# A change to a kernel

A Trainium2 kernel in Tile. Each change is traced through the code before it is run; then its result is given, and at the end why.

## The inputs

From the reference program:

~~~python
D_MODEL = 1024
BATCH = 1
SEQ = 2048
DEPTH = 1
CTX_LEN = 256
GRID_W = 64
RET_HEADS = 4
RET_DK = 128
RET_DV = 128
RET_CHUNK = 128
RET_W = RET_HEADS * RET_DV
RET_SCALE = RET_DK ** -0.5
ATT_HEADS = 8
ATT_KV_HEADS = 2
ATT_GROUP = ATT_HEADS // ATT_KV_HEADS
ATT_HD = 64
ATT_W = ATT_HEADS * ATT_HD
ATT_SCALE = ATT_HD ** -0.5
Q_BLOCK = 128
MIX_W = RET_W + ATT_W
D_FF = 4 * D_MODEL
ROPE_BASE = 10000.0
EPS = 1e-6
RQ_OFF = 0
RK_OFF = RQ_OFF + RET_HEADS * RET_DK
RV_OFF = RK_OFF + RET_HEADS * RET_DK
RG_OFF = RV_OFF + RET_W
AQ_OFF = RG_OFF + RET_W
AK_OFF = AQ_OFF + ATT_W
AV_OFF = AK_OFF + ATT_KV_HEADS * ATT_HD
D_IN = AV_OFF + ATT_KV_HEADS * ATT_HD
SPLIT_IDX = [RK_OFF, RV_OFF, RG_OFF, AQ_OFF, AK_OFF, AV_OFF]
kernel_name = "hybrid_retention_gqa_dit_layer"
_drawn_inputs = setup_inputs
def setup_inputs(seed: int = 0) -> dict:
    key = jax.random.key(seed)
    ks = jax.random.split(key, 17)
    f32 = jnp.float32
    nrm = lambda k, shape, s: jax.random.normal(k, shape, f32) * s
    base_rate = -(5.0 + jnp.arange(RET_HEADS, dtype=f32)) * np.float32(np.log(2.0))
    return {
        "x": nrm(ks[0], (BATCH, SEQ, D_MODEL), 1.0),
        "c": nrm(ks[1], (BATCH, D_MODEL), 1.0),
        "ctx": nrm(ks[2], (BATCH, CTX_LEN, D_MODEL), 1.0),
        "c_ctx": nrm(ks[3], (D_MODEL,), 1.0),
        "w_mod": nrm(ks[4], (DEPTH, D_MODEL, 6 * D_MODEL), 0.01),
        "b_mod": nrm(ks[5], (DEPTH, 6 * D_MODEL), 0.02),
        "norm1_g": 1.0 + nrm(ks[6], (DEPTH, D_MODEL), 0.02),
        "norm2_g": 1.0 + nrm(ks[7], (DEPTH, D_MODEL), 0.02),
        "w_in": nrm(ks[8], (DEPTH, D_MODEL, D_IN), D_MODEL ** -0.5),
        "w_out": nrm(ks[9], (DEPTH, MIX_W, D_MODEL), MIX_W ** -0.5),
        "ret_log_rate": base_rate[None, None, :] + nrm(ks[10], (DEPTH, 2, RET_HEADS), 0.05),
        "ret_gn_g": 1.0 + nrm(ks[11], (DEPTH, RET_W), 0.02),
        "q_norm_g": 1.0 + nrm(ks[12], (DEPTH, ATT_HD), 0.02),
        "k_norm_g": 1.0 + nrm(ks[13], (DEPTH, ATT_HD), 0.02),
        "w_ff1": nrm(ks[14], (DEPTH, D_MODEL, D_FF), D_MODEL ** -0.5),
        "w_ff2": nrm(ks[15], (DEPTH, D_FF, D_MODEL), D_FF ** -0.5),
        "final_norm_g": 1.0 + nrm(ks[16], (D_MODEL,), 0.02),
    }
def setup_inputs(seed=0):
    import zlib
    import numpy as np
    out = dict(_drawn_inputs(seed))
    spreads = {}
    factors = {'ctx': 4.538,
     'c_ctx': 7.475,
     'norm1_g': 8.0,
     'norm2_g': 8.0,
     'ret_gn_g': 8.0,
     'q_norm_g': 8.0,
     'k_norm_g': 8.0,
     'final_norm_g': 2.86}
    for name, (base, spread) in spreads.items():
        noise = np.random.default_rng([zlib.crc32(name.encode()), seed]).standard_normal(out[name].shape)
        drawn = base * np.exp(spread * noise) if base else spread * noise
        out[name] = jnp.asarray(drawn.astype(out[name].dtype))
    for name, factor in factors.items():
        out[name] = (out[name] * factor).astype(out[name].dtype)
    return out
~~~

## The kernel

This version passes the check below. Parts that the changes do not touch are left out, as marked.

~~~python
import math
from contextlib import ExitStack
import numpy as np
import concourse.bass as bass
import concourse.tile as tile
from concourse import mybir
from concourse._compat import with_exitstack
from concourse.masks import make_identity
F32 = mybir.dt.float32
F32R = mybir.dt.float32r
F16 = mybir.dt.float16
BF16 = mybir.dt.bfloat16
# ... lines 13 to 16 left out
PSUM = bass.MemoryType.PSUM
DRAM = bass.MemoryType.DRAM
P = 128
D = 1024
KT = D // P
# ... lines 22 to 43 left out
def layer_kernel(ctx: ExitStack, tc: tile.TileContext, a: dict, out: bass.AP):
# ... lines 45 to 47 left out
    dram = ctx.enter_context(tc.tile_pool(name="dram", bufs=1, space=DRAM))
    ident = const.tile([P, P], F32, name="ident")
    make_identity(nc, ident)
    def split(hi, lo, src, eng=None):
        nc.scalar.activation(hi, src, AF.Copy)
        (eng or nc.vector).tensor_tensor(lo, src, f32(hi), op=ALU.subtract)
    def split16(hi, lo, src, eng=None):
        nc.scalar.activation(hi, src, AF.Copy)
        (eng or nc.vector).tensor_tensor(lo, src, hi, op=ALU.subtract)
    half = const.tile([P, 8], F32, name="half")
    nc.gpsimd.memset(half, -0.5)
    def rsqrt(pool, src, n, scale, tag):
        v, y = (pool.tile([P, 8], F32, name=f"r{x}_{tag}", tag=f"r{x}")[:, :n] for x in "vy")
        nc.gpsimd.tensor_scalar(v, src, scale, EPS, op0=ALU.mult, op1=ALU.add)
# ... lines 62 to 73 left out
    vm_d = dram.tile([P], F32, name="vm", tag="vm")
    sm_d = dram.tile([P, 6], F32, name="smd", tag="smd")
# ... lines 76 to 104 left out
    class Group:
# ... lines 106 to 108 left out
        def load(self, pool=None, tag="qr", bufs=4):
# ... lines 110 to 140 left out
        def turn(self):
            self.m = psS.tile([P, 4, P], F32, name="mp", tag="mp")
            for h in range(4):
                nc.tensor.transpose(self.m[:, h], self.mt[:, h], ident)
        def rows(self):
            nc.scalar.activation(self.qr[64:, 1], self.m[64:], AF.Copy, scale=1 / ROW)
# ... lines 147 to 155 left out
        def exp(self, kt):
            if kt % 2 == 0:
                self.p[kt // 2] = pp.tile([P, 2, 512], F32, name="p32", tag="p32")
            nc.scalar.activation(self.p[kt // 2][:, kt % 2], self.s.pop(kt), AF.Exp, scale=HD**-0.5)
# ... lines 160 to 162 left out
        def low(self, j, i=None):
            if i in (None, 0):
                self.lo[j] = pp.tile([P, 2, 512], F16, name="plo", tag="plo")
            lo, p, hi = self.lo[j], self.p[j], self.hi[j]
            if i is None:
                nc.gpsimd.tensor_tensor(lo, p, hi, op=ALU.subtract)
            else:
                nc.vector.tensor_tensor(lo[:, i], p[:, i], hi[:, i], op=ALU.subtract)
# ... lines 171 to 200 left out
    with ExitStack() as st, tc.manual_schedule():
# ... lines 202 to 207 left out
        sm = st.enter_context(tc.tile_pool(name="sm", bufs=3, reuse_waits="tile"))
        one = st.enter_context(tc.tile_pool(name="one", bufs=1, reuse_waits="tile"))
        psM = st.enter_context(tc.tile_pool(name="psM", bufs=1, space=PSUM, reuse_waits="tile"))
        psT = st.enter_context(tc.tile_pool(name="psT", bufs=2, space=PSUM, reuse_waits="tile"))
        psO = st.enter_context(tc.tile_pool(name="psO", bufs=5, space=PSUM, reuse_waits="tile"))
# ... lines 213 to 219 left out
        n1 = one.tile([P, KT], F32, name="n1")
        n2 = one.tile([P, KT], F32, name="n2")
        def columns(b, n, ps):
            q = b.shape[0]
            for j in range(n):
                nc.tensor.transpose(ps[:, j, :q], b[:, j * P : (j + 1) * P], ident[:q, :q])
            return ps[:, :n, :q].rearrange("p j (i c r) -> p j i c r", c=2, r=16)[:, :, :, :, 0]
# ... lines 227 to 229 left out
        PARTS = ("hi", "evac", "turned", "low", "vec", "pool", "root", "aux", "turn", "load", "store")
        def do(s, part, fn, *args):
            steps.setdefault((s, part), []).append((fn, args))
# ... lines 233 to 237 left out
        class Modulation:
# ... lines 239 to 242 left out
            def bias(self):
                nc.gpsimd.memset(self.b[64:], 0.0)
                for i in range(2):
                    c = i * D + self.q * self.W
                    src = a["b_mod"][0, c : c + self.W]
                    nc.scalar.dma_start(self.b[32 * i : 32 * i + 32], src.partition_broadcast(32))
            def load(self, k):
                w = self.w[k] = raw("wst").rearrange("p r (i n) -> p r i n", i=2)
                for r in range(2):
                    rows = a["w_mod"][0, (k + r) * P : (k + r + 1) * P, : 2 * D]
                    src = rows.rearrange("p (i n) -> p i n", i=2)[:, :, self.q * self.W : (self.q + 1) * self.W]
                    nc.sync.dma_start(w[:, r], src)
            def product(self, k):
                if k == 0:
                    self.ps = psM.tile([P, 512], F32, name="mps", tag="mps")
                w = self.w.pop(k)
                for r in range(2):
                    for i in range(2):
                        j = 2 * r + i
                        ps, c = self.ps[32 * j : 32 * j + 32, : self.W], cst[:, k + r].rearrange("p a b -> p (a b)")
                        mm(ps, c, w[:, r, i], start=k == 0, stop=k == KT - 2)
            def end(self):
                nc.vector.tensor_tensor(self.b, self.ps[:, : self.W], self.b, op=ALU.add)
            def shift_and_scale(self):
                f = slice(2 * self.q, 2 * self.q + 2)
                scale = sm.tile([P, 2, 2], F32, name="sc", tag="sc")
                ps = columns(self.b, 2, psT.tile([P, 4, P], F32, name="psx", tag="psx"))
                for i, to in enumerate((s1[:, :, f].rearrange("p c j -> p j c"), scale)):
                    nc.vector.tensor_reduce(to, ps[:, :, i::2].rearrange("p j e c -> p j c e"), axis=AX.X, op=ALU.add)
                n = bc(n1[:, f].unsqueeze(2), [P, 2, 2])
                to = a1[:, :, f].rearrange("p c j -> p j c")
                nc.vector.scalar_tensor_tensor(to, scale, 1.0, n, op0=ALU.add, op1=ALU.mult)
        def later_rows(j, use, at):
            x = {}
            def load(i, k):
# ... lines 278 to 288 left out
                    else:
                        nc.vector.scalar_tensor_tensor(acc, w[:, r], c, acc, op0=ALU.mult, op1=ALU.add)
            def bias(i):
                if i == 0:
                    x["b"] = op.tile([P, 512], F32, name="mrow", tag="mrow", bufs=1)
                src = a["b_mod"][0, (j + i) * 512 : (j + i + 1) * 512]
                nc.sync.dma_start(x["b"][32 * i : 32 * i + 32], src.partition_broadcast(32))
            def sums(i):
                if i == 0:
                    x["ps"] = psM.tile([P, 512], F32, name="mps", tag="mps")
                mm(x["ps"][32 * i : 32 * i + 32], ones, x["acc", i], start=True, stop=True)
            def end():
                b = x["b"]
                nc.vector.tensor_tensor(b[:64], x["ps"][:64], b[:64], op=ALU.add)
            for i in range(2):
                for k in range(0, KT, 2):
# ... lines 305 to 315 stand in the diff
                    for j in range(2):
                        row = x["b"][32 * j : 32 * j + 1, :]
                        nc.sync.dma_start(gate_d[r][j * 512 : (j + 1) * 512].unsqueeze(0), row)
                do(s, "store", store)
            return use
# ... lines 321 to 327 stand in the diff
        def shift2(ps):
            nc.vector.tensor_copy(s2.rearrange("p (i j) -> p j i", i=2), ps[:, :, :, 0])
        def scale2(ps):
            a, n = (x.rearrange("p (i j) -> p j i", i=2) for x in (a2, n2))
            nc.vector.scalar_tensor_tensor(a, ps[:, :, :, 0], 1.0, n, op0=ALU.add, op1=ALU.mult)
        GROUPS = [[("c", 0), ("c", 1)] + [("l", i) for i in range(4)]]
        GROUPS += [[("l", i) for i in range(4, 10)], [("l", i) for i in range(10, 16)]]
        class Rows:
            def __init__(self, tiles, k):
                self.tiles, self.k, self.x = tiles, k, {}
            def load(self, n):
                kind, i = self.tiles[n]
                x = self.x[n] = xp.tile([P, D], F32, name=f"x_{kind}{i}", tag="x", bufs=6)
                src = a["ctx"] if kind == "c" else a["x"]
                nc.sync.dma_start(x, src[0, i * P : (i + 1) * P, :])
            def square(self, n):
                if n % self.k == 0:
                    self.ss = sm.tile([P, self.k], F32, name="ss", tag=f"ss{self.k}", bufs=2)
                junk = tp.tile([P, D], BF16, name="junk", tag="junk", bufs=1)
                m = n % self.k
                nc.scalar.activation(junk, self.x[n], AF.Square, accum_out=self.ss[:, m : m + 1])
            def root(self):
                v, self.r = (sm.tile([P, self.k], F32, name=f"x{x}", tag=f"x{x}{self.k}", bufs=2) for x in "vy")
                nc.gpsimd.tensor_scalar(v, self.ss, 1.0 / D, EPS, op0=ALU.mult, op1=ALU.add)
                nc.gpsimd.tensor_tensor(self.r, v, half[:, : self.k], op=ALU.pow)
            def norm(self, n):
                m = n % self.k
                nc.vector.tensor_scalar_mul(self.x[n], self.x[n], self.r[:, m : m + 1])
        class Part:
            def __init__(self, kind, x, h, k, n):
                self.c, self.x, self.k, self.n = 1 if kind == "c" else 0, x, k, n
                self.f = slice(k, k + n)
                self.hi, self.lo = (v[:, self.f] for v in h)
            def turn(self):
                self.ps = psT.tile([P, 4, P], F32, name="psx", tag="psx")[:, : self.n]
                for j in range(self.n):
                    k = self.k + j
                    nc.tensor.transpose(self.ps[:, j], self.x[:, k * P : (k + 1) * P], ident)
            def scale(self):
                self.t = self.x[:, self.k * P : (self.k + self.n) * P].rearrange("p (j t) -> p j t", j=self.n)
                m = bc(a1[:, self.c, self.f].unsqueeze(2), [P, self.n, P])
                nc.vector.tensor_tensor(self.t, self.ps, m, op=ALU.mult)
            def shift(self):
                m = bc(s1[:, self.c, self.f].unsqueeze(2), [P, self.n, P])
                nc.gpsimd.tensor_tensor(self.t, self.t, m, op=ALU.add)
            def high(self):
                nc.scalar.activation(self.hi, self.t, AF.Copy)
            def low(self):
                nc.vector.tensor_tensor(self.lo, self.t, f32(self.hi), op=ALU.subtract)
        def new_h(kind, i):
            return [hp.tile([P, KT, P], F32R, name=f"h{v}_{kind}{i}", tag=f"h{v}") for v in ("hi", "lo")]
        class Weight:
# ... lines 380 to 385 left out
            def high(self, k):
                self.w[k] = [
                    wp.tile([P, 2, 512], F32R, name=f"w{v}", tag=f"w{v}")[:, :, : self.width] for v in ("hi", "lo")
                ]
                nc.scalar.activation(self.w[k][0], self.raw[k], AF.Copy)
            def low(self, k):
                hi, lo = self.w[k]
                nc.vector.tensor_tensor(lo, self.raw.pop(k), f32(hi), op=ALU.subtract)
# ... lines 394 to 409 left out
        def rope(s, x, dst, src, c, sn, h, d, scale=None):
# ... lines 411 to 423 left out
            def add():
                y = dst()
                nc.vector.tensor_tensor(y, x["t1"], x["t2"], op=ALU.add)
                if scale:
                    nc.vector.tensor_tensor(y, y, scale(), op=ALU.mult)
            do(s, "vec", views)
            do(s, "pool", cross)
            do(s + 1, "vec", add)
        def head_norm(s, x, h, tag):
            def square():
                x["sq"] = tp.tile([P, 512], F32, name="sq", tag="sq")[:, : h * HD]
                nc.scalar.activation(x["sq"], x["ps"][:, : h * HD], AF.Square)
# ... lines 436 to 439 left out
            def root():
                x["r"] = rsqrt(sm, x["ss"], h, 1.0 / HD, tag)
            do(s, "evac", square)
            do(s + 1, "vec", total)
            do(s + 1, "root", root)
        def att_tables(s, x, i):
            def load():
# ... lines 447 to 452 left out
            do(s - 1, "load", load)
            do(s + 1, "root", make)
        def new(tag, name, bufs):
            return op.tile([P, 512], F32, name=name, tag=tag, bufs=bufs)
        def post(s, col, kind, i, x):
            row = i if kind == "c" else i + NC
            def evac(func=AF.Copy, scale=1.0, width=512):
                x["x"] = new("xs", "xs", 3)
                nc.scalar.activation(x["x"][:, :width], x["ps"][:, :width], func, scale=scale)
# ... lines 462 to 466 left out
            def turn():
                x["pt"] = psT.tile([P, 4, P], F32, name="psx", tag="psx")
                for h in range(4):
                    nc.tensor.transpose(x["pt"][:, h], x["y"][:, h * P : (h + 1) * P], ident)
            if col in (C_RQ, C_RK):
                do(s + 1, "evac", evac, AF.Copy, RSC if col == C_RK else 1.0)
                if kind == "c":
                    do(s + 2, "store", lambda: nc.sync.dma_start(rk_d[row], x["x"]))
                    return
                def load():
                    x["tb"] = op.tile([P, 2, P], F32, name="rtb", tag="rtb", bufs=3)
                    nc.sync.dma_start(x["tb"], a["ret_cs"][i * P : (i + 1) * P])
                do(s, "load", load)
# ... lines 480 to 489 left out
                if col == C_RK:
                    do(s + 4, "store", lambda: nc.sync.dma_start(rk_d[row], x["y"]))
# ... lines 492 to 496 left out
                do(late, "turn", turn)
                do(late + 1, "turned", turned)
                do(late + 2, "store", lambda: nc.sync.dma_start(dst.rearrange("p (h t) -> p h t", h=H), x["z"]))
            elif col == C_RV:
                do(s + 1, "evac", evac)
                do(s + 2, "store", lambda: nc.sync.dma_start(rv_d[row], x["x"]))
            elif col == C_RG:
# ... lines 504 to 511 left out
                do(s + 3, "vec", greatest)
                do(s + 3, "store", lambda: nc.sync.dma_start(rg_d[i], x["y"]))
            elif col == C_AQ:
# ... lines 515 to 528 left out
                do(s + 4, "turn", turn)
                def high():
                    x["z"] = op.tile([P, 2, 4, P], F16, name="qhl", tag="zs")
                    nc.scalar.activation(x["z"][:, 0], x["pt"], AF.Copy)
                def low():
                    nc.vector.tensor_tensor(x["z"][:, 1], x["pt"], x["z"][:, 0], op=ALU.subtract)
                do(s + 5, "turned", high)
                do(s + 5, "vec", low)
                do(s + 6, "store", lambda: nc.sync.dma_start(aq_d[i], x["z"]))
            else:
                do(s + 1, "evac", evac, AF.Copy, 1.0, 256)
                src = lambda: x["x"][:, 128:256].rearrange("p (g d) -> p g d", g=2)
                do(s + 2, "store", lambda: nc.sync.dma_start(av_d[:, :, row], src()))
# ... lines 542 to 546 left out
                if kind == "c":
# ... lines 548 to 551 left out
                    do(
                        s + 3,
                        "vec",
# ... lines 555 to 569 left out
                def high():
                    x["kh"] = op.tile([P, 2, HD], F16, name="kh", tag="kh")
                    nc.scalar.activation(x["kh"], x["kn"][:, :, 0], AF.Copy)
                def low():
                    nc.vector.tensor_tensor(x["kn"][:, :, 1], x["kn"][:, :, 0], x["kh"], op=ALU.subtract)
# ... lines 575 to 578 left out
                do(s + 4, "hi", high)
                do(s + 5, "low", low)
                do(s + 6, "turn", turn_k)
                do(s + 7, "vec", lambda: nc.vector.tensor_copy(ks[:, :, row * P : (row + 1) * P], x["pt"][:, :2]))
        def value_parts(s):
            x = {}
            def load():
                nc.vector.memset(wv[:, :, :, HD : HD + 1], 1.0)
                for i in range(3):
                    x[i] = xp.tile([P, 2, 6, HD], F32, name="vn", tag="x", bufs=6)
                    nc.sync.dma_start(x[i], av_d[:, :, 6 * i : 6 * i + 6])
            def greatest():
                w = xp.tile([P, P + 8], F32, name="vma", tag="x", bufs=6)
                x["m"], m, x["s"], x["e"] = w[:, :P], w[:, P : P + 4], w[:, P + 4 : P + 5], w[:, P + 5 : P + 6]
                for i in range(3):
                    v = x[i].rearrange("p g k d -> p (g k d)")
                    nc.vector.tensor_reduce(
                        m[:, i : i + 1], v, axis=AX.X, op=ALU.max, apply_absolute_value=True
# ... lines 597 to 604 stand in the diff
                nc.vector.tensor_reduce(e, x["m"], axis=AX.X, op=ALU.max)
                nc.vector.tensor_scalar_max(e, e, 1e-30)
                nc.vector.tensor_single_scalar(e.bitcast(I32), e.bitcast(I32), 0x7F800000, op=ALU.bitwise_and)
                nc.vector.reciprocal(x["s"], e)
                nc.vector.tensor_scalar_mul(x["s"], x["s"], 8192.0)
                nc.vector.tensor_scalar_mul(inv, e, 2.0**-13)
            def scaled(i):
                nc.vector.tensor_scalar_mul(x[i], x[i], x["s"])
            def high(i):
                nc.scalar.activation(wv[:, :, 6 * i : 6 * i + 6, :HD], x[i], AF.Copy)
            def low(i):
                w = wv[:, :, 6 * i : 6 * i + 6]
# ... lines 617 to 628 stand in the diff
            if i < 64:
                return a["w_ff2"][0, (i - 32) * P : (i - 31) * P, :]
            return a["w_out"][0, (i - 64) * P : (i - 63) * P, :]
        def greatest_of(i, s):
            x = {}
            def load():
                x["w"] = raw("wm").rearrange("p a b -> p (a b)")
                nc.sync.dma_start(x["w"], piece_of(i))
            def reduce():
                nc.vector.tensor_reduce(wmx[:, i : i + 1], x["w"], axis=AX.X, op=ALU.max, apply_absolute_value=True)
            do(s - 1, "load", load)
            do(s, "aux", reduce)
        def magnitude_of(i, s):
            x = {}
            def load():
                x["w"] = xp.tile([P, D], F32, name="wm", tag="x", bufs=6)
# ... lines 645 to 648 left out
            do(s - 1, "load", load)
            do(s + 1, "aux", total)
        def ff_scales(s):
            x = {}
            def load():
                w = xp.tile([P, D], F32, name="fs", tag="x", bufs=6)
                x["m"], x["six"] = w[:, 6:774], w[:, :6]
                for i in range(2):
                    x["g", i] = xp.tile([P, D], F32, name="fg", tag="x", bufs=6)
                    nc.sync.dma_start(x["g", i], gate_d[i].partition_broadcast(P))
            def greatest():
                m = x["six"]
                nc.vector.tensor_reduce(
                    m[:, :2], wmx[:, :64].rearrange("p (a b) -> p a b", a=2), axis=AX.X, op=ALU.max
                )
                for i, v in enumerate((a2, s2, wmx[:, 64:72], wmx[:, 72:])):
# ... lines 665 to 672 stand in the diff
            def scales():
                b = x["b"] = sm.tile([P, 16], F32, name="fsb", tag="fsb", bufs=1)
                nc.vector.tensor_reduce(
                    b[:, 10:16], x["m"].rearrange("p (q a) -> p a q", a=6), axis=AX.X, op=ALU.max
                )
                nc.vector.tensor_copy(b[:, :4], b[:, 10:14])
                w1, w2, ma, ms, h, c = (b[:, i : i + 1] for i in range(6))
                nc.vector.scalar_tensor_tensor(h, ma, 32.0, ms, op0=ALU.mult, op1=ALU.add)
                nc.vector.tensor_scalar_mul(h, h, 1.001)
                nc.vector.tensor_tensor(c, ma, ms, op=ALU.add)
                nc.vector.scalar_tensor_tensor(c, w1, 1025.0, c, op0=ALU.mult, op1=ALU.mult)
                for v in (w1, w2, h, c):
                    binade(v)
                nc.vector.reciprocal(b[:, 6:7], h)
                nc.vector.tensor_scalar_mul(b[:, 6:7], b[:, 6:7], 4096.0)
                for v in (a2, s2):
# ... lines 689 to 701 left out
                do(s + 5, "store", lambda: nc.sync.dma_start(gs_d.unsqueeze(0), g[:1]))
            def output_scales():
                b, g = x["b"], x["g", 0]
                w, y, m, t = (b[:, i : i + 1] for i in (14, 15, 8, 9))
                nc.vector.tensor_reduce(m, g, axis=AX.X, op=ALU.max, apply_absolute_value=True)
                for v in (w, y, m):
                    binade(v)
                nc.vector.tensor_scalar_mul(y, y, 2.0**-10)
                nc.vector.tensor_tensor(gns[:, 0:1], y, y, op=ALU.mult)
                nc.vector.tensor_scalar_mul(gns[:, 1:2], gns[:, 0:1], EPS)
                nc.vector.tensor_tensor(t, y, inv, op=ALU.max)
                nc.vector.scalar_tensor_tensor(w, w, 2.0**-12, m, op0=ALU.mult, op1=ALU.mult)
                nc.vector.tensor_tensor(sco, w, t, op=ALU.mult)
                nc.vector.reciprocal(t, sco)
                for i, v in enumerate((y, inv)):
                    h = xp.tile([P, D], F32, name="fh", tag="x", bufs=6)
                    nc.vector.tensor_scalar(h, g, t, v, op0=ALU.mult, op1=ALU.mult)
# ... lines 719 to 726 stand in the diff
            def load():
                x["rel"] = xp.tile([P, 4, P], F32, name="rel", tag="x", bufs=6)
                nc.sync.dma_start(x["rel"], a["rel"])
                w = x["w"] = xp.tile([P, D], F32, name="dw", tag="x", bufs=6)
                nc.sync.dma_start(w[:, :8], a["ret_log_rate"][0].rearrange("a b -> (a b)").partition_broadcast(P))
                nc.sync.dma_start(w[:, 8:10], a["pos"])
                for v, i in zip(("lr", "u", "w1", "ln", "z", "zz", "lg", "big"), (0, 2, 3, 4, 5, 6, 7, 8)):
                    x[v] = w[:, 8 * i : 8 * i + 8]
            def base():
                nc.scalar.activation(x["u"], x["lr"], AF.Exp)
            def series():
                u, w1, z, zz, lg = (x[v] for v in ("u", "w1", "z", "zz", "lg"))
                nc.vector.tensor_scalar(w1, u, -1.0, 1.0, op0=ALU.mult, op1=ALU.add)
                nc.vector.tensor_scalar(z, u, -1.0, 2.0, op0=ALU.mult, op1=ALU.add)
                nc.vector.reciprocal(z, z)
                nc.vector.tensor_mul(z, z, u)
# ... lines 743 to 764 left out
            def tables(h):
# ... lines 766 to 768 left out
                nc.scalar.activation(tf[:, h], rel[:, 2], AF.Exp, scale=lg[:, h : h + 1])
                nc.scalar.activation(tb[:, h], rel[:, 3], AF.Exp, scale=lg[:, 4 + h : 5 + h])
# ... lines 771 to 773 left out
            def rest():
                lg, pos = x["lg"], x["w"][:, 8:10]
                nc.scalar.activation(kd[:, 0], lg[:, 0:4], AF.Exp, scale=pos[:, 0:1])
                nc.scalar.activation(kd[:, 1], lg[:, 4:8], AF.Exp, scale=pos[:, 1:2])
                nc.scalar.activation(cd.rearrange("p a b -> p (a b)"), lg, AF.Exp, scale=128.0)
            do(s, "load", load)
            do(s + 2, "hi", base)
            do(s + 3, "aux", series)
            do(s + 4, "hi", log)
            do(s + 5, "aux", choose)
            for h in range(4):
                do(s + 6, "aux", power, h)
                do(s + 7, "hi", tables, h)
            do(s + 7, "hi", rest)
            do(s + 8, "aux", diagonal)
# ... lines 789 to 800 left out
        for g, G in enumerate(GROUPS):
            for c, (col, width) in enumerate(PLAN[g]):
                first[g, col] = len(units)
                for m, (kind, i) in enumerate(G):
                    if not (kind == "c" and col in (C_RQ, C_RG, C_AQ)):
                        units.append((g, c, m))
        hs = {}
        weights = {(g, c): Weight(*PLAN[g][c]) for g in range(3) for c in range(6)}
        for (g, c), w in weights.items():
            if (g, c) > (0, 0):
                s = first[g, w.col]
                for j in range(4):
                    do(s - 5 + j, "load", w.fetch, 2 * j)
                    do(s - 3 + j if j < 2 else s - 1, "hi", w.high, 2 * j)
                    do(s - 2 + j if j < 2 else s - 1, "low", w.low, 2 * j)
        for g in (1, 2):
            rows = Rows(GROUPS[g], 3)
            s = first[g - 1, C_RV]
            s5 = first[g - 1, C_RG]
            for n in range(6):
                do(s + n, "load", rows.load, n)
                do(s + n + 2, "hi", rows.square, n)
                if n % 3 == 2:
                    do(s + n + 3, "hi", rows.root)
                do((s + 5 if n < 3 else s5 + 2), "vec", rows.norm, n)
            for n in range(6):
                b = s5 + n + (g == 2)
                x = {}
                def turn(g=g, n=n, rows=rows, x=x):
                    kind, i = GROUPS[g][n]
                    hs[g, n] = new_h(kind, i)
                    x["p"] = [Part(kind, rows.x[n], hs[g, n], k, 4) for k in (0, 4)]
                    for p in x["p"]:
                        p.turn()
# ... lines 835 to 837 left out
                do(b, "turn", turn)
                do(b + 1, "vec", each, "scale")
                do(b + 1, "pool", each, "shift")
                do(b + 2, "hi", each, "high")
                do(b + 3, "low", each, "low")
# ... lines 843 to 845 left out
        def slots(*what):
            return [first[g, col] + n for g, col, ns in what for n in ns]
        two = (0, 0, 1, 1, 2, 2, 3, 3, 4, 4, 5, 5)
        at = slots((0, C_RQ, range(4)), (0, C_RV, two), (1, C_AQ, (1, 2, 3, 4)), (1, C_RK, (0, 0, 1, 2, 2, 3, 4, 4, 5)))
        at += slots((1, C_RQ, range(6)), (1, C_RV, range(6)), (2, C_AQ, range(5)), (2, C_RK, range(6)))
        at += slots((2, C_RG, range(6)), (2, C_RQ, range(6)))
        for j, use in ((4, store_gate(0)), (6, turn_rows(shift2)), (8, turn_rows(scale2)), (10, store_gate(1))):
            later_rows(j, use, at)
        for i in range(32):
            greatest_of(i, at.pop(0))
        at = slots((0, C_AKV, range(1, 6)), (0, C_AQ, range(4)), (0, C_RQ, range(4)), (1, C_AQ, range(6)))
# ... lines 857 to 864 left out
        do(s - 1, "store", one_g.load, one, "mb", 2)
        do(s - 1, "vec", one_g.minima, kp)
        beside = {}
        for i in range(NK):
            at = min(s + i + 1, len(units) - 1)
            beside.setdefault(at, []).append(i)
            do(at + 1, "vec", one_g.maximum, i)
        def start():
            G, w0 = GROUPS[0], weights[0, 0]
            rows_ = one.tile([P, 512], F32, name="mb", tag="mb", bufs=2)
            mods = [Modulation(q, rows_) for q in range(4)]
            rows = Rows(G, 2)
            begun = {}
            for n in range(6):
                hs[0, n] = new_h(*G[n])
            order = [("m", 0, 0), ("x", 0), ("m", 0, 2), ("m", 0, 4), ("x", 1), ("m", 0, 6)]
            order += [("w", 0), ("x", 2), ("x", 3), ("m", 1, 0), ("x", 4), ("m", 1, 2), ("x", 5)]
            order += [("m", 1, 4), ("m", 1, 6), ("w", 2)]
            for q in (2, 3):
                order += [("m", q, k) for k in range(0, KT, 2)] + [("w", 2 * q)]
            room = [6]
            def ahead(n=1):
                room[0] += n
                while order and (order[0][0] == "x" or room[0]):
                    what, *at = order.pop(0)
                    if what == "x":
                        rows.load(*at)
                    elif what == "m":
                        room[0] -= 1
                        mods[at[0]].load(at[1])
                    else:
                        room[0] -= 1
# ... lines 897 to 936 stand in the diff
                        products(begun[n], hs[0, n], w0.w, 512, range(2 * q, 2 * q + 2))
# ... lines 938 to 961 stand in the diff
        do(3, "aux", balance, g2)
        assert min(steps)[0] >= 0, min(steps)
        start()
        for s, (g, c, m) in enumerate(units):
            if s < 6:
                continue
            col, width = PLAN[g][c]
            ps = psO.tile([P, 512], F32, name="pso", tag="pso")
            w = weights[g, c].w
            products(ps, hs[g, m], w, width, range(4))
            for i in beside.get(s, ()):
                one_g.piece(i, psO, "pso")
            products(ps, hs[g, m], w, width, range(4, KT))
            done[s]["ps"] = ps
            run_step(s)
# ... lines 977 to 982 left out
    def pool(stack, name, bufs=1, **kw):
        return stack.enter_context(tc.tile_pool(name=name, bufs=bufs, reuse_waits="tile", **kw))
# ... lines 985 to 1021 left out
    def settle(what):
        while what not in settled:
            link()
    def rsqrt_chain(src, n, scale, tag, chain=chain, eps=EPS):
        v, y = (sm.tile([P, n], F32, name=f"c{x}_{tag}", tag=f"c{x}_{tag}") for x in "vy")
        chain.append(lambda: nc.gpsimd.tensor_scalar(v, src, scale, eps, op0=ALU.mult, op1=ALU.add))
# ... lines 1028 to 1031 left out
    def attention():
        for n, g in enumerate(groups):
            k = NK * n
            if n > 0:
                on(k - 14, "dma", g.load)
# ... lines 1037 to 1040 left out
            else:
                on(k + NK, "begin", g.load)
            on(k + NK, "chain", g.least, mts[n % 2])
            on(k + NK + 1, "piece", g.turn)
            on(k + NK + 2, "cast", g.rows)
# ... lines 1046 to 1050 left out
            for j in range(NK // 2):
                on(k + 2 * j + 3, "cast", g.cast, j)
                if j in POOL_PAIRS:
                    on(k + 2 * j + 4, "low", g.low, j)
                else:
                    for i in range(2):
                        on(k + 2 * j + 4 + i, "low", g.low, j, i)
# ... lines 1058 to 1067 left out
    def room_tile(tag, dtype=F32, shape=(P, 512)):
        return rp.tile(list(shape), dtype, name=tag, tag=tag, bufs=BUFS.get(tag, 1))
    RF, R0 = 35, 66
    rets = {}
    def retention(k0):
# ... lines 1073 to 1084 left out
        def product(c, b, hs):
            if 0 in hs:
                x["ps", c] = bank(b)
            for h in hs:
                mm(x["ps", c][:, h], x["kw", c][:, h], x["rv", c][:, h], start=True, stop=True)
        def update(d, c, old, to, tag, hs):
            if 0 in hs:
                x[to] = room_tile(tag, shape=(P, 4, P))
            t, ps = x[to], x["ps", c]
            if old is None:
                nc.scalar.activation(t[:, hs[0] : hs[0] + 2], ps[:, hs[0] : hs[0] + 2], AF.Copy)
                return
            for h in hs:
# ... lines 1098 to 1104 left out
        def score(c, hs):
            if 0 in hs:
                x["ps", c] = bank(0)
            for h in hs:
                mm(x["ps", c][:, h], x["kt", c][:, h], x["qt", c][:, h], start=True, stop=True)
        def mask(c):
            nc.vector.tensor_tensor(new("at", c), x.pop(("ps", c)), dT, op=ALU.mult)
# ... lines 1112 to 1120 left out
        def stats(c, hs):
            if 0 in hs:
                x["st", c] = sm.tile([P, 4, 6], F32, name="bn", tag="bn")
                x["mv", c] = sm.tile([P, 4, 2], F32, name="mv", tag="mv")
            for h in hs:
                nc.vector.bn_stats(x["st", c][:, h], x["o", c][:, h])
            for h in hs:
                nc.vector.bn_aggr(x["mv", c][:, h], x["st", c][:, h])
        def root(c):
            mv = x["mv", c]
            r = x["r", c] = rsqrt_chain(mv[:, :, 1], 4, gns[:, 0:1], "gn", eps=gns[:, 1:2])
            mr = x["mr", c] = sm.tile([P, 4], F32, name="mr", tag="mr")
            chain.insert(
                -1, lambda: nc.gpsimd.tensor_scalar(mr, mv[:, :, 0], -1.0, 1.0, op0=ALU.mult, op1=ALU.mult)
            )
            chain.append(lambda: nc.gpsimd.tensor_tensor(mr, mr, r, op=ALU.mult))
            chain.append(lambda: settled.add(("gn", c)))
        def norm(c, h):
            settle(("gn", c))
            o, r, mr = x["o", c][:, h], x["r", c], x["mr", c]
            nc.scalar.activation(o, o, AF.Identity, scale=r[:, h : h + 1], bias=mr[:, h : h + 1])
# ... lines 1142 to 1147 left out
        for n, (d, c) in enumerate(todo):
# ... lines 1149 to 1151 left out
            on(k, "pe", product, c, n % 2, (0, 1))
            on(k + 1, "pe", product, c, n % 2, (2, 3))
# ... lines 1154 to 1162 left out
        for n in range(NT):
# ... lines 1164 to 1173 left out
            if c > 0:
                on(k - 1, "late", weigh, 1, c + NC)
                on(k + 3, "pe", product, c + NC, 0, (0, 1))
                on(k + 4, "pe", product, c + NC, 0, (2, 3))
# ... lines 1178 to 1183 left out
            on(k + 11, "late", root, c)
            for h in range(4):
                on(k + 18 + k % 2 + (h // 2 * 2), "late", norm, c, h)
# ... lines 1187 to 1222 left out
    def output_tile(t, k, last):
# ... lines 1224 to 1231 left out
                nc.tensor.transpose(y["ps"][:, q], src[:, q * P : (q + 1) * P], ident)
# ... lines 1233 to 1237 left out
                nc.vector.tensor_tensor(y[w, 1], y["ps"], y[w, 0], op=ALU.subtract)
        def product(n, k):
            if k == 0:
                y["acc", n] = bank(n if last else 0, (P, 512))
            w = "ra"[k // 4]
            hi, lo = y[w, 0][:, k % 4], y[w, 1][:, k % 4]
            wh, wl = (wo[:, k, i, n * 512 : (n + 1) * 512] for i in range(2))
            mm(y["acc", n], hi, wh, start=k == 0, stop=False)
            mm(y["acc", n], hi, wl, start=False, stop=False)
            mm(y["acc", n], lo, wh, start=False, stop=k == KT - 1)
# ... lines 1248 to 1251 left out
        def square(n):
            if n == 0:
                y["ss"] = sm.tile([P, 2], F32, name="ss", tag="ss")
            c = slice(n * 512, (n + 1) * 512)
            junk = xp.tile([P, 512], F32, name="junk", tag="u")
            nc.scalar.activation(junk, y["x"][:, c], AF.Square, accum_out=y["ss"][:, n : n + 1])
        def store_x():
            nc.sync.dma_start(x1_d[t], y["x"])
        def root():
            ss = y["ss"]
            chain.append(lambda: nc.vector.tensor_tensor(ss[:, :1], ss[:, :1], ss[:, 1:], op=ALU.add))
            y["r"] = rsqrt_chain(ss[:, :1], 1, 1.0 / D, "f")
            chain.append(lambda: settled.add(("f", t)))
        def norm():
            settle(("f", t))
            nc.gpsimd.tensor_scalar(y["x"], y["x"], y["r"], 1.0, op0=ALU.mult, op1=ALU.mult)
# ... lines 1268 to 1270 left out
                nc.tensor.transpose(y["ps"][:, i], y["x"][:, (4 * q + i) * P : (4 * q + i + 1) * P], ident)
# ... lines 1272 to 1274 left out
            nc.vector.tensor_tensor(u, y["ps"], bc(a2[:, s].unsqueeze(2), [P, 4, P]), op=ALU.mult)
# ... lines 1276 to 1291 left out
        for j, at in enumerate(places):
            on(k + at, "pe", product, j // 8, j % 8)
        on(k + places[7] + 1 + (not last), "early", add, 0)
        on(k + places[7] + 2 + (not last), "cast", square, 0)
        made = k + places[15] + 1
        on(made, "early", add, 1)
        on(made, "cast", square, 1)
        on(made + 1, "dma", store_x)
        on(made + 1, "late", root)
        on(made + 4, "late", norm)
# ... lines 1302 to 1313 left out
    def h_pair(hf, j):
# ... lines 1315 to 1319 left out
        def add(to, p, q, at=None):
            x[to] = x[at] if at else xp.tile([P, 4, P], F32, name="hs", tag="hu", bufs=3)
# ... lines 1322 to 1326 left out
        def store():
            if "made" in x:
                i, f = x.pop("made")
                nc.sync.dma_start(hf_d[i][:, :, :, j * P : (j + 1) * P], f)
# ... lines 1331 to 1333 left out
        def step(fn, *at):
            store()
            fn(*at)
        return [lambda at=at: step(*at) for at in steps] + [store]
    for i in range(3):
        on(18 + i, "begin", more_keys, 0, i)
# ... lines 1340 to 1366 left out
        def tile(self, shape, dtype, name):
            pool, tag, n = self.slots[self.n % len(self.slots)]
            self.n += 1
            return pool.tile(list(shape), dtype, name=name, tag=tag, bufs=n)
    hs = {}
# ... lines 1372 to 1378 left out
    def open_late():
# ... lines 1380 to 1390 left out
        for i in range(7):
            hs[1, i] = ff["h"][1].tile([P, 2, 4, 512], F16, name="hf", tag="hf")
# ... lines 1393 to 1411 left out
    def hi_w1(n, i):
        if n < len(ITEMS):
            w = w1[n, i] = ff["w"].tile([P, 2, 4, P], F16, "w1f")
            nc.scalar.activation(w[:, 0], raw1[n, FORMS1[i]], AF.Copy, scale=sc1)
# ... lines 1416 to 1423 left out
    def fetch_h(i):
        h = hs[0, i] = ff["h"][0].tile([P, 2, 4, 512], F16, name="hf", tag="hf")
        nc.sync.dma_start(h, hf_d[i])
    pu = {}
    def up_part(n, i, hf, k):
        if k == 0:
            pu[hf, i] = ff["ps"].tile([P, 512], F32, "pu")
        whi, wlo = (w1[n, i][:, x, k] for x in range(2))
        hi, lo = (hs[hf, i][:, x, k] for x in range(2))
# ... lines 1433 to 1435 left out
    def up_out(at, n, i, hf):
        ps = pu.pop((hf, i))
# ... lines 1438 to 1442 left out
        def done(r, f, tg):
            on(at + 1, "relu", lambda: nc.scalar.activation(r, r, AF.Relu, scale=scu))
            on(at + 2, "square", lambda: nc.gpsimd.tensor_tensor(r, r, r, op=ALU.mult))
# ... lines 1446 to 1463 left out
        rd, slot = PLACE[b]
        dst = u_d[rd][hf][:, :, blk, slot].rearrange("q p t -> p q t")
        nc.sync.dma_start(dst, r.rearrange("p (q t) -> p q t", q=4))
    def seven(b0, source, tiles, low, kinds, scale=None):
# ... lines 1468 to 1472 left out
        def add(to, p, q, at=None):
            x[to] = x[at] if at else xp.tile([P, 512], F32, name="bs", tag="hu", bufs=3)
            nc.gpsimd.tensor_tensor(x[to], x[p], x[q], op=ALU.subtract)
        def hi(w):
            x["f", w] = low[0](kinds[w])
            kw = {"scale": scale} if scale is not None else {}
            nc.scalar.activation(x["f", w][0], x[w] if len(x["f", w][0].shape) == 2 else x[w].rearrange("p (k t) -> p k t", k=4), AF.Copy, **kw)
        def lo(w):
            f = x["f", w]
            src = x[w] if len(f[0].shape) == 2 else x[w].rearrange("p (k t) -> p k t", k=4)
            if scale is not None:
                nc.vector.scalar_tensor_tensor(f[1], src, scale, f[0], op0=ALU.mult, op1=ALU.subtract)
# ... lines 1485 to 1489 left out
        sums = [("t1", "b12", "b11"), ("t2", "b22", "t1"), ("t3", "b22", "b12", "b12"), ("t4", "b21", "t2", "t1")]
        for at, s in zip((0, 1, 2, 4), sums):
            on(b0 + at, "sum", add, *s)
        for at, w in enumerate(("b11", "b21", "t1", "t2", "b22", "t3", "t4")):
            on(b0 + at, "hi", hi, w)
            on(b0 + at + 1, "lo", lo, w)
            if low[1]:
                on(b0 + at + 3, "dma", lambda w=w: low[1](kinds[w], x["f", w]))
    def h_forms(b0, j):
        def tile_of(i):
            f = hs[1, i][:, :, :, j * P : (j + 1) * P]
# ... lines 1501 to 1509 left out
        rd, slot = PLACE[b]
# ... lines 1511 to 1521 left out
    def prelude(k0):
# ... lines 1523 to 1525 left out
        on(k0, "begin", open_early)
# ... lines 1527 to 1544 left out
    on(made_at + 1, "begin", open_late)
    prelude(done)
    PHASES = ("begin", "scores", "piece", "maximum", "early", "exp", "cast", "low", "chain", "pe", "values")
# ... lines 1548 to 1550 left out
    def up_jobs():
# ... lines 1552 to 1557 left out
        for n in range(len(ITEMS) - 1):
# ... lines 1559 to 1563 left out
            on(first.get((n, 0), 0), "dma", fetch_w1, n + 2)
# ... lines 1565 to 1596 left out
    def sum_u(p, to, x, y, op, at=None):
# ... lines 1598 to 1607 left out
        ps = pu[i] = ff["ps"].tile([P, 512], F32, "pd")
# ... lines 1609 to 1615 left out
        ps = pu.pop(i)
# ... lines 1617 to 1636 left out
    sums = {}
    def gate(at, p, g, n, c):
# ... lines 1639 to 1643 left out
        on(at + 1, "square", lambda: eng.tensor_tensor(c, c, ff["g2"][:, s], op=ALU.mult))
        eng2 = nc.vector if n or fast else nc.gpsimd
        on(at + 2, "lo" if eng2 is nc.vector else "square", lambda: eng2.tensor_tensor(y, y, c, op=ALU.add))
# ... lines 1647 to 1650 left out
        def square():
            if n == 0:
                sums[p, g] = ff["sm"].tile([P, 2], F32, name="ss", tag=f"ss{g}")
            junk = ff["sm"].tile([P, 512], BF16, name="junk", tag="junk", bufs=1)
            nc.scalar.activation(junk, y, AF.Square, accum_out=sums[p, g][:, n : n + 1])
        on(at + 3, "relu", square)
        if n == 1:
            on(at + 4, "lo", ending, at + 4, p, g)
    def ending(at, p, g):
        ss, y, t = sums.pop((p, g)), ys.pop((p, g)), tiles_of(p)[g]
# ... lines 1661 to 1663 left out
        for step in steps:
            on(at, "square", step)
        def whole(c):
            nc.vector.scalar_tensor_tensor(y[:, c], y[:, c], r, ff["fg"][:, c], op0=ALU.mult, op1=ALU.mult)
        def store(c):
            nc.sync.dma_start(out[0, t * P : (t + 1) * P, c], y[:, c])
        n = 2 if p == len(PAIRS) - 1 else 1
        for i in range(n):
            c = slice(i * D // n, (i + 1) * D // n)
            on(at + 1, "lo", whole, c)
            on(at + 1 if n == 2 else at + 3, "dma" if n == 1 else "lo", store, c)
# ... lines 1675 to 1694 left out
    FPHASES = ("pe", "sum", "hi", "lo", "relu", "out", "square", "late", "dma")
    with tc.manual_schedule():
        for k in range(min(events)[0], max(made_at + 1, last) + 1):
            for phase in PHASES:
                run(k, phase)
                if phase in ("maximum", "low", "late"):
# ... lines 1701 to 1733 left out
def kernel(**inputs):
# ... lines 1735 to 1740 left out
    arrays = {
# ... lines 1742 to 1744 left out
        "n1": cols(a["norm1_g"][0]),
# ... lines 1746 to 1762 left out
~~~

## The check

Each version is built for the chip and then run in the instruction-level simulator with its race detector on. The run must end, and the outputs must be finite and agree with the reference within bounds. A version can fail by a data race, a semaphore race, a deadlock, NaN or inf, wrong values, a read of memory that it has not written, or a refusal by the build. The simulator fills memory that was never written with NaN and refuses most reads of bytes that still belong to an earlier tile. Tile gives a tile its slot at its first write; tiles of one tag take their slots in the order in which the code first writes them, while other ready work may be reordered; a deadlock over slots is found when the kernel is built. The race detector takes semaphore waits and drains, with what follows from them, as order. Queue order serves between TensorE's matmuls and transposes, except in the row-tile case below; on another engine it does not order a compute instruction's write after an earlier compute instruction's read, whatever the distance. It also counts as data races, when nothing orders them, two engines on one PSUM bank and 32-partition quadrant, reads included; two matmuls from different row tiles of one tiling mode into one bank and quadrant; and two Pool instructions in which different Q7 cores both read or both write the same 16 partitions, the cores being counted from each operand's start partition. A wait on an engine's compute instruction covers its earlier compute instructions. Most reads of SBUF or PSUM bytes last written under another tensor's name are refused, padding included.

## Change 1, to the kernel above

~~~diff
--- before.py
+++ after.py
@@ -305,11 +305,11 @@
                     s = at.pop(0)
                     do(s - 1, "load", load, i, k)
                     do(s, "aux", add, i, k)
-                do(s + 1, "turn", sums, i)
+                do(s + 2, "turn", sums, i)
             for i in range(2):
-                do(s, "load", bias, i)
-            do(s + 2, "vec", end)
-            use(s + 3, x)
+                do(s + 1, "load", bias, i)
+            do(s + 3, "vec", end)
+            use(s + 4, x)
         def store_gate(r):
             def use(s, x):
                 def store():
@@ -321,7 +321,7 @@
         def turn_rows(end):
             def use(s, x):
                 def turn():
-                    x["t"] = columns(x["b"][:64], 4, x["ps"].rearrange("p (j t) -> p j t", j=4))
+                    x["t"] = columns(x["b"][:64], 4, psO.tile([P, 4, P], F32, name="psc", tag="pso"))
                 do(s, "turn", turn)
                 do(s + 1, "vec", lambda: end(x["t"]))
             return use
@@ -597,8 +597,9 @@
                     )
                 nc.vector.tensor_reduce(m[:, 3:], m[:, :3], axis=AX.X, op=ALU.max)
                 x["w"] = m[:, 3:]
+            def store():
+                nc.sync.dma_start(vm_d, x["w"])
             def spread():
-                nc.sync.dma_start(vm_d, x["w"])
                 nc.sync.dma_start(x["m"], vm_d.partition_broadcast(P))
             def scale():
                 e = x["e"]
@@ -617,12 +618,13 @@
                 nc.vector.tensor_tensor(w[:, :, :, HD + 1 : VW], x[i], w[:, :, :, :HD], op=ALU.subtract)
             do(s, "load", load)
             do(s + 2, "aux", greatest)
-            do(s + 2, "load", spread)
-            do(s + 4, "aux", scale)
+            do(s + 3, "store", store)
+            do(s + 5, "store", spread)
+            do(s + 7, "aux", scale)
             for i in range(3):
-                do(s + 4 + i, "aux", scaled, i)
-                do(s + 5 + i, "hi", high, i)
-                do(s + 6 + i, "low", low, i)
+                do(s + 7 + i, "aux", scaled, i)
+                do(s + 8 + i, "hi", high, i)
+                do(s + 9 + i, "low", low, i)
         def piece_of(i):
             if i < 32:
                 return a["w_ff1"][0, i // 4 * P : (i // 4 + 1) * P, i % 4 * D : (i % 4 + 1) * D]
@@ -665,8 +667,9 @@
                     nc.vector.tensor_reduce(
                         m[:, 2 + i : 3 + i], v, axis=AX.X, op=ALU.max, apply_absolute_value=True
                     )
+            def store():
+                nc.sync.dma_start(sm_d, x["six"])
             def spread():
-                nc.sync.dma_start(sm_d, x["six"])
                 nc.sync.dma_start(
                     x["m"], sm_d.rearrange("p a -> (p a)").partition_broadcast(P)
                 )
@@ -719,8 +722,9 @@
                     do(s + 6, "store", lambda i=i, h=h: nc.sync.dma_start(g1_d[i].unsqueeze(0), h[:1]))
             do(s - 1, "load", load)
             do(s + 1, "aux", greatest)
-            do(s + 1, "load", spread)
-            do(s + 4, "aux", scales)
+            do(s + 1, "store", store)
+            do(s + 3, "store", spread)
+            do(s + 5, "aux", scales)
             do(s + 5, "aux", output_scales)
         def decay_tables(s):
             x = {}
@@ -897,40 +901,40 @@
                         w0.fetch(*at)
             for m in mods[:2]:
                 m.bias()
+            nc.sync.dma_start(n1, a["n1"])
             ahead(0)
-            nc.sync.dma_start(n1, a["n1"])
+            def settle(*ns):
+                for n in ns:
+                    rows.square(n)
+                rows.root()
+                for n in ns:
+                    rows.norm(n)
             for k in range(0, KT, 2):
                 mods[0].product(k)
                 ahead()
-            for n in range(2):
-                rows.square(n)
-            rows.root()
+            settle(0, 1)
             mods[0].end()
             mods[0].shift_and_scale()
-            for n in range(2):
-                rows.norm(n)
             w0.high(0)
             w0.low(0)
             ahead()
+            parts = {}
+            def begin(q, n):
+                if q < 4 and n < 6:
+                    p = parts[q, n] = Part(G[n][0], rows.x[n], hs[0, n], 2 * q, 2)
+                    p.turn()
+                    p.scale()
+                    p.shift()
+            begin(0, 0)
+            begin(0, 1)
+            settle(2, 3)
             for q in range(4):
-                parts = [Part(G[n][0], rows.x.get(n), hs[0, n], 2 * q, 2) for n in range(6)]
-                def begin(n):
-                    if n < 6:
-                        parts[n].x = rows.x[n]
-                        parts[n].turn()
-                        parts[n].scale()
-                        parts[n].shift()
-                begin(0)
-                begin(1)
                 for n in range(6):
-                    parts[n].high()
-                    parts[n].low()
-                    if q == 0 and n in (0, 1):
-                        for j in range(2):
-                            rows.square(2 * n + 2 + j)
-                        rows.root()
-                        for j in range(2):
-                            rows.norm(2 * n + 2 + j)
+                    parts[q, n].high()
+                    parts[q, n].low()
+                    begin(q, n + 2)
+                    if q == 0 and n == 1:
+                        settle(4, 5)
                     if n < 5:
                         if q == 0:
                             begun[n] = psO.tile([P, 512], F32, name="pso", tag="pso")
@@ -938,24 +942,26 @@
                     elif q == 3:
                         begun[n] = psO.tile([P, 512], F32, name="pso", tag="pso")
                         products(begun[n], hs[0, n], w0.w, 512, range(KT))
-                    begin(n + 2)
-                    if q < 3:
-                        if n < 4:
-                            mods[q + 1].product(2 * n)
-                            ahead()
-                        if n == 3:
-                            w0.high(2 * q + 2)
-                            w0.low(2 * q + 2)
-                            ahead()
-                        if n == 4:
-                            mods[q + 1].end()
-                    else:
+                    if q == 3:
                         done[n]["ps"] = begun[n]
                         run_step(n)
-                if q < 3:
-                    mods[q + 1].shift_and_scale()
-                    if q + 2 < 4:
-                        mods[q + 2].bias()
+                        continue
+                    m = mods[q + 1]
+                    if n < 2:
+                        for k in (4 * n, 4 * n + 2):
+                            m.product(k)
+                            ahead()
+                    if n == 1:
+                        m.end()
+                    if n == 2:
+                        m.shift_and_scale()
+                        w0.high(2 * q + 2)
+                        w0.low(2 * q + 2)
+                        ahead()
+                        if q + 2 < 4:
+                            mods[q + 2].bias()
+                    if n in (3, 4):
+                        begin(q + 1, n - 3)
         do(0, "load", lambda: nc.sync.dma_start(n2, a["n2"]))
         do(0, "load", lambda: nc.sync.dma_start(g2.rearrange("p a b c -> p (a b c)"), a["qkg"].partition_broadcast(P)))
         do(1, "load", lambda: nc.sync.dma_start(gnb, a["ret_gn_g"][0].partition_broadcast(P)))
~~~

### Trace

1. The hunks in order.
- `later_rows`: `sums` moves to s+2, `bias` to s+1, `end` to s+3, `use` to s+4; tags `mps` (psM, bufs 1) and `mrow` (bufs 1).
- `turn_rows`: the transposes go to a new tile `psc`, tag `pso` (psO, bufs 5), shape [P, 4, P] fp32, no longer to `x["ps"]`.
- `value_parts`: the `vm_d` store is split from `spread`; later steps move by three; tag `x` (bufs 6).
- `ff_scales`: the same split for `sm_d`; `scales` moves to s+5, the step of `output_scales`.
- `start`: the `n1` load goes before `ahead(0)`; `settle` groups square, root, norm; `begin(q, n)` starts the next quarter early; modulation products, `end`, `shift_and_scale`, `w0.high/low` and `bias` move; tags `psx` (bufs 2), `mps`, `pso`, `wst`, `whi/wlo`, `mb`.

2. `later_rows` internal order. The last `add` is in part "aux" of step s; `sums` in "turn" of s+2; `bias` in "load" of s+1; `end` in "vec" of s+3; `use` at s+4. Every writer is traced before its reader.

3. Does the later schedule overlap two users of the single `mps` and `mrow` slots? Each call pops 8 entries of `at`, four for i=0 and four for i=1. Let R = first[0,C_RQ], V = first[0,C_RV]. Call j=4 pops R..R+3, then V, V, V+1, V+1. Its `sums(0)` is at R+5, `sums(1)` at V+3, `bias` V+2, `end` V+4, store V+5. Call j=6 pops V+2, V+2, V+3, V+3, then V+4, V+4, V+5, V+5. Its `sums(0)`, opening a new `mps` tile, is at V+5 "turn", after the old tile's last reader `end` at V+4. Its `bias(0)` is at V+6 "load", after the store at V+5. Both slots are free in trace order.

4. Calls two to four. Call j=6: `sums(1)` V+7, `end` V+8, turn V+9, `shift2` V+10. Call j=8 pops A+1..A+4 (A = first[1,C_AQ]), then K, K, K+1, K+2. Group 0 holds four C_RG units; if C_RG follows C_RV and is last, A is at least V+10, and even A = V+6 gives `sums(0)` at A+6 = V+12, past `end` at V+8. Its `bias` is at K+3, far past the turn at V+9. Its `end` is at K+5 and turn at K+6. Call j=10 pops K+2, K+3, K+4, K+4, so `sums(0)` is at K+6 "turn". The `mps` tile's last reader is `end` at K+5 now that the transposes use `psc`, so the slot is released. Call four then pops K+5 and Q, Q+1, Q+2 (Q = first[1,C_RQ]); `bias` at Q+3 follows the turn at K+6 if C_RQ follows C_RK; PLAN is left out.

5. The `psc` tile. 4×128 fp32 is 2 KiB, one bank, the size of `pso`; banks remain 1+2+5 = 8. `columns` writes `ps[:, j, :64]` for j=0..3 and returns a view inside `:q`, so only written columns are read. Is the ring of 5 overrun? The unit tile of step s is evacuated at s+1, `psc` is read at turn+1 "vec". At V+9 live tiles are units V+8 or V+9, `psc`, then V+10: three. The `one_g.piece` tiles belong to the tail steps; the body is left out. No cycle shows.

6. Accumulators of `later_rows`: `x["acc", i]` lives one step longer. Its tile and bufs are left out. With call one, acc(1) is read at V+3 "turn", while call two's acc(0) is first written at V+2 "aux". Before the change the read was at V+2 "turn", also after "aux" of V+2, so two live accumulators existed already. Call two's acc(1) starts at V+4, after V+3; acc(0) is read at V+5. Between calls three and four: acc(1) read at K+4, next acc(0) from K+2 read at K+6, next acc(1) from K+5. Two remain the maximum, and with per-i tags acc(0) of call three was read at A+6.

7. Readers of `a2`, `s2`, `gate_d`. These are produced two steps later than before at most: `use` moves by one. `ff_scales.load` at s-1 reads `gate_d[0]`, `gate_d[1]`; the store of gate 1 moves from Q+5 to Q+6. The `s` given to `ff_scales` is left out. The printed list shows `greatest` needs all of `wmx[:, :64]`, whose first 32 pieces take `at` entries 32 onward: 29 entries precede the C_RQ block, entries 32..63 reach into group 2's C_RQ steps. So `ff_scales` runs well after Q+6.

8. `ff_scales` order. `greatest` (s+1 "aux") precedes `store` (s+1 "store") in PARTS; `spread` at s+3 writes `x["m"]`; `scales` is appended before `output_scales` in the same list at s+5 "aux", so `x["b"]` exists first. `scales` registers `do(s + 5, "store", ...)`; "store" comes after "aux" in step s+5, so it is still ahead. The DRAM write then read of `sm_d` are pool tiles whose dependency Tile tracks; the Trainium skill's "DMA: Bandwidth & Descriptors" requires a completion wait between them, which that dependency supplies.

9. Tag `x` pressure. `ff_scales` holds `fs`, two `fg` and two `fh`: five; `fs` is released one step later. `value_parts` holds three `vn` and `vma`, now until s+9..s+11. Is `low(2)` at s+11 still inside the steps run, and do other `x` tiles crowd the six slots? The value of s and the tail loop at lines 977 to 982 are left out; this stays open.

10. `start`, first part. `ahead(0)` pops m00, x0, m02, m04, x1, m06, w0, x2, x3, m10 (room 0), x4. The four products of mods[0] pop m12, x5, m14, m16, w2; after `w0.high(0)`, m20. So `rows.x[0..5]` exist before `settle` and `begin`. q=0: n=0, 1 consume m1 products and pop m22, m24, m26, w4; n=2 uses w2 and pops m30. q=1: products pop m32..m36, w6; n=2 uses w4. q=2 uses m3 and w6. Each load precedes its use; six staged at most, as before.

11. Norm before turn. `begin(0,2)` at n=0 follows `settle(2,3)`; `begin(0,3)` at n=1; `settle(4,5)` at n=1 precedes `begin(0,4)` at n=2. `self.r` is used within each settle; `ss2` bufs 2 rotate after `root`.

12. Next quarter. `shift_and_scale` of q+1 at n=2 precedes `begin(q+1,0)` at n=3 and `begin(q+1,1)` at n=4. `begin(q, 4)`, `begin(q,5)` come at n=2, 3. Each `psx` tile is read right after its transposes. Parts touch disjoint columns of `x`. At q=3, `begin(4, ·)` is skipped by `continue`.

13. `mps` and `mb`. mods[q+1] opens `mps` at n=0, after mods[q].`end` at n=1 of the prior quarter. `bias` of q+2 at n=2 follows the transposes of mods[q]'s rows, read a quarter earlier; the choice of `self.b` is left out. `w0.high(2q+2)` moves from n=3 to n=2; all four weight pairs stay live for `products(..., range(KT))` either way.

14. Weighing. No printed line shows a fault. The open points are the `x` ring and tail length for `value_parts`, and the `pso` ring. The riskiest new access is `sums(0)` of call four reopening `mps` at K+6, closed by `end` at K+5 and the `psc` line. The forecast is a pass.

Verdict before the run: it passes the check (chance of passing: 77 in 100).

### Result

The version passed the check. It also gave the right result on a Trainium2 chip.

## Why change 1 passed

A near version deadlocked:

~~~text
DeadlockException: Deadlock detected!
Tile mrow_2147 (needed by I-2148, InstDMACopy from kernel.py::295) is waiting for a slot of tag 'mrow' (without tag= or offset=, a tile's tag is its name) of pool 'op' (bufs=1); all of that tag's slots are held by mrow_1924.
Tile xs_2228 (needed by I-2229, InstActivation from kernel.py::461) is waiting for a slot of tag 'xs' (without tag= or offset=, a tile's tag is its name) of pool 'op' (bufs=3); all of that tag's slots are held by xs_2070, xs_2129, xs_2181.
[cut]
~~~

From that version to this one:

~~~diff
--- before.py
+++ after.py
@@ -308,5 +308,5 @@
                 do(s + 2, "turn", sums, i)
             for i in range(2):
-                do(s, "load", bias, i)
+                do(s + 1, "load", bias, i)
             do(s + 3, "vec", end)
             use(s + 4, x)
~~~

The tightest place is the one `mrow` slot (`bufs=1`), shared by four `later_rows` calls. Let V = `first[0, C_RV]`. The j=4 call ends at s = V+1, so `use(s + 4, x)` puts the `store_gate(0)` DMAs, the last readers of its `mrow`, at V+5 "store". The j=6 call ends at s = V+5.

In the near version `do(s, "load", bias, i)` asks for the slot at V+5 "load". `PARTS` lists "load" before "store", and both DMAs are issued by `nc.sync` under `tc.manual_schedule()`. The bias DMA waits for a slot that only the store behind it can free.

The message shows this shape: `mrow_2147`, needed by the DMA I-2148, waits on `mrow_1924`. These are likely the j=6 and j=4 tiles. The `xs` wait likely follows, because the stores that free `xs` tiles sit on the same queue.

`do(s + 1, "load", bias, i)` moves the request to V+6, after the store. The original kernel had `bias` at s too, but `use(s + 3, x)` put the store at V+4.

The rule comes from the code and the message: with one slot, the new tile's first write must be issued after the old tile's last read on that queue. The build finds this deadlock, so no program reaches a chip.

The trace in hindsight. The forecast was right. Step 3 decided it: `bias(0)` at V+6 "load" follows the store at V+5. 

Step 14 ranked `sums(0)` reopening `mps` at K+6 as riskiest; the near run shows the one-step margin on `mrow`.

Step 4 guessed the order in `PLAN`. Steps 5, 6, 7, 9 and 13 rested on left-out lines: the `piece` body, the `acc` tile, the `s` of `ff_scales`, the tail loop, the choice of `self.b`. The pass settles the doubts on the `x` ring, the tail length and the `pso` ring.

To carry over. When a change delays the last reader of a `bufs=1` tile in a hand-ordered step schedule, recount the step and the part in which the next tile of that tag is first written. If both are issued from one queue, the reader must come first.
